# A change to a kernel

A Trainium2 kernel in raw Bass. Each change is traced through the code before it is run; then its result is given, and at the end why.

## The inputs

From the reference program:

~~~python
D_MODEL = 2048
BATCH = 1
SEQ = 512
DEPTH = 1
D_MIX = D_MODEL
N_MIXERS = 4
D_GROUP = D_MIX // N_MIXERS
HEAD_DIM = 128
N_HEADS = D_GROUP // HEAD_DIM
CHUNK = 128
CONV_WIDTH = 3
POOL_WINDOWS = (2, 4, 8, 16)
N_POOL = len(POOL_WINDOWS)
D_IN_PROJ = D_GROUP + 2 * D_GROUP + 3 * D_GROUP + D_GROUP
N_EXPERT_GROUPS = 4
EXPERTS_PER_GROUP = 8
N_EXPERTS = N_EXPERT_GROUPS * EXPERTS_PER_GROUP
TOP_K = 2
D_EXPERT = 768
MOE_BLOCK = 128
EPS = 1e-6
kernel_name = "hybrid_fourier_sgu_conv_pool_hmoe_encoder"
_drawn_inputs = setup_inputs
def setup_inputs(seed: int = 0) -> dict:
    key = jax.random.key(seed)
    ks = jax.random.split(key, 20)
    f32 = jnp.float32
    L = DEPTH
    def nrm(k, shape, scale):
        return jax.random.normal(k, shape, f32) * scale
    return {
        "x": nrm(ks[0], (BATCH, SEQ, D_MODEL), 1.0),
        "mix_norm": 1.0 + nrm(ks[1], (L, D_MODEL), 0.02),
        "w_in": nrm(ks[2], (L, D_MODEL, D_IN_PROJ), D_MODEL ** -0.5),
        "w_fourier": nrm(ks[3], (L, D_GROUP, D_GROUP), D_GROUP ** -0.5),
        "w_spatial": nrm(ks[4], (L, N_HEADS, CHUNK, CHUNK), CHUNK ** -0.5),
        "b_spatial": 1.0 + nrm(ks[5], (L, N_HEADS, CHUNK), 0.1),
        "conv_w": nrm(ks[6], (L, CONV_WIDTH, D_GROUP), CONV_WIDTH ** -0.5),
        "w_pool": nrm(ks[7], (L, N_POOL, HEAD_DIM, HEAD_DIM), HEAD_DIM ** -0.5),
        "pool_scale": 1.0 + nrm(ks[8], (L, D_GROUP), 0.1),
        "out_norm": 1.0 + nrm(ks[9], (L, N_MIXERS, D_GROUP), 0.02),
        "w_out": nrm(ks[10], (L, D_MIX, D_MODEL), D_MIX ** -0.5),
        "ffn_norm": 1.0 + nrm(ks[11], (L, D_MODEL), 0.02),
        "w_group": nrm(ks[12], (L, D_MODEL, N_EXPERT_GROUPS), D_MODEL ** -0.5),
        "b_group": nrm(ks[13], (L, N_EXPERT_GROUPS), 0.01),
        "w_router": nrm(ks[14], (L, D_MODEL, N_EXPERTS), D_MODEL ** -0.5),
        "b_router": nrm(ks[15], (L, N_EXPERTS), 0.01),
        "w_gate": nrm(ks[16], (L, N_EXPERTS, D_MODEL, D_EXPERT), D_MODEL ** -0.5),
        "w_up": nrm(ks[17], (L, N_EXPERTS, D_MODEL, D_EXPERT), D_MODEL ** -0.5),
        "w_down": nrm(ks[18], (L, N_EXPERTS, D_EXPERT, D_MODEL), D_EXPERT ** -0.5),
        "final_norm": 1.0 + nrm(ks[19], (D_MODEL,), 0.02),
    }
def setup_inputs(seed=0):
    import zlib
    import numpy as np
    out = dict(_drawn_inputs(seed))
    spreads = {}
    factors = {'ffn_norm': 2.684, 'b_group': 5.406, 'b_router': 6.74, 'final_norm': 2.912}
    for name, (base, spread) in spreads.items():
        noise = np.random.default_rng([zlib.crc32(name.encode()), seed]).standard_normal(out[name].shape)
        drawn = base * np.exp(spread * noise) if base else spread * noise
        out[name] = __import__('jax').numpy.asarray(drawn.astype(out[name].dtype))
    for name, factor in factors.items():
        out[name] = (out[name] * factor).astype(out[name].dtype)
    return out
~~~

## The kernel

This version passes the check below. Parts that the changes do not touch are left out, as marked.

~~~python
from contextlib import ExitStack
import concourse.bass as bass
import numpy as np
from concourse import mybir
F32 = mybir.dt.float32
F32R = mybir.dt.float32r
I32 = mybir.dt.int32
U32 = mybir.dt.uint32
ALU = mybir.AluOpType
ACT = mybir.ActivationFunctionType
AX = mybir.AxisListType
P = 128
T = 512
D = 2048
DG = 512
HD = 128
NH = DG // HD
NT = T // P
KT = D // P
# ... lines 20 to 25 left out
G = 4
EG = 8
E = G * EG
DE = 768
HF = DE // 2
FT = DE // P
SLOTS = 64
NSPLIT = T // SLOTS - 1
OVER = 2 * T // SLOTS
# ... lines 35 to 40 stand in the diff
GROUPS = (0, 1, 3, 2)
FOURIER, SPATIAL, POOLING, CONV = range(4)
IN_UNITS = NCH * NU
UNITS = IN_UNITS + NT * NU
RAW = 3
QK = KT // 2
# ... lines 47 to 52 left out
C_MIX, C_OUT, C_FFN, C_SCALE, C_CONV = 0, KT, 2 * KT, 3 * KT, 3 * KT + NH
NCOL = C_CONV + 3 * NH
def build(nc, x, mix_norm, w_in, w_fourier, w_spatial, b_spatial, conv_w, w_pool, pool_scale, out_norm,
# ... lines 56 to 58 left out
    with ctx:
        def sem(name):
            return ctx.enter_context(nc.semaphore(name))
        KB = 256
        R = 32 * KB
        with ExitStack() as first:
            _, split_h, split_w0, split_w1 = [first.enter_context(nc.sbuf_tensor(f"split_{name}", [P, R], F32R))
# ... lines 66 to 68 left out
        ps = ctx.enter_context(nc.psum_tensor("banks", [P, 8, 512], F32))
        x2_dram = nc.dram_tensor("x2_rows", (T, D), F32).ap()
        def at(off, *dims):
            n = int(np.prod(dims))
            r = min(off // R, 4)
            off -= r * R
            v = regions[r][:, off:off + n]
            if len(dims) == 2:
                v = v.rearrange("p (a b) -> p a b", a=dims[0])
            if len(dims) == 3:
                v = v.rearrange("p (a b c) -> p a b c", a=dims[0], b=dims[1])
            if len(dims) == 4:
                v = v.rearrange("p (a b c d) -> p a b c d", a=dims[0], b=dims[1], c=dims[2])
            return v
        X, H, W0, W1, Z, RAWS, CD, SM = (k * KB for k in (0, 32, 64, 96, 128, 176, 200, 201))
# ... lines 84 to 97 left out
        ab = at(X + 16 * KB, NT, NH, 2 * HD)
# ... lines 99 to 116 left out
        ones = at(o, P); o += P
        before = at(o, P); o += P
        rstd_x = at(o, T)
        tokens = at(o, T)
        wr = at(o, KT, G + E); o += KT * (G + E)
        cols = at(o, NCOL); o += NCOL
        bias36 = at(o, G + E); o += G + E
        lg = at(o, NT, G + E); o += NT * (G + E)
        gain_pk = at(o, KT); o += KT
        edges = at(o, NH, 2, PAD); o += NH * 2 * PAD
        iota = at(o, P); o += P
        stat = at(o, 24); o += 24
        part = at(o, NT, 4); o += 4 * NT
        eps = at(o, 1); o += 1
# ... lines 131 to 136 stand in the diff
        slot = at(o, NT, 2); o += NA
        gidx = [at(o + k, 1).bitcast(U32) for k in (0, 1)]; o += 2
        planned = at(o, 2, 6); o += 12
        over_f = at(o, OVER + 1); o += OVER + 1
# ... lines 141 to 151 left out
        pick = at(W0 + 28 * KB, NA, P)
        hTe = at(W1 + 24 * KB, KT, SLOTS)
        act = at(W1 + 28 * KB, HF)
        aT = at(W1 + 28 * KB + HF, HF // P, P)
# ... lines 156 to 162 stand in the diff
        Q = at(o, NT, E); o += NT * E
        t1 = at(o, NT, E); o += NT * E
        les = at(o, NT, EG); o += NT * EG
        les2 = at(o, NT, EG); o += NT * EG
        r8 = at(o, NT, EG); o += NT * EG
        oh = at(o, 2, NT, EG); o += 2 * NT * EG
        ohg = at(o, NT, G); o += NT * G
        lgm = at(o, NT, G); o += NT * G
        r4 = at(o, NT, G); o += NT * G
        v4 = at(o, 12, NT); o += 12 * NT
        extra = at(o, E); o += E
        over_end = at(o, E); o += E
        over_v = at(o, E); o += E
        assert o <= Z, (o, Z)
        split_cmp = at(W0 + 24 * KB, E, NSPLIT)
        id_cmp = at(W0 + 26 * KB, OVER, E)
        zero32 = at(W0 + 25 * KB, E)
        def slot_of(n):
            return n if n <= RING else (n - RING - 1) % RING
        def y_rows(y, b, c):
            g = b ^ c
            return y[c][g * SLOTS:(g + 1) * SLOTS, :].rearrange("p (a b) -> p a b", a=2)
# ... lines 185 to 187 left out
        wg_v = w_gate[0].rearrange("e (p k) n -> e p k n", k=KT)
        wu_v = w_up[0].rearrange("e (p k) n -> e p k n", k=KT)
# ... lines 190 to 204 left out
        consts = sem("consts")
# ... lines 206 to 212 left out
        ab_ps, ab_stored = sem("ab_ps"), sem("ab_stored")
# ... lines 214 to 223 left out
        xo_ps, x2_stored = sem("xo_ps"), sem("x2_stored")
        x2_sq, x2_rms = sem("x2_sq"), sem("x2_rms")
        x2_saved = [sem("x2_saved0"), sem("x2_saved1")]
        xt_ps, xt_stored = sem("xt_ps"), sem("xt_stored")
# ... lines 228 to 234 stand in the diff
        silu_ready, act_ready = sem("silu_ready"), sem("act_ready")
        at_ps, at_ready = sem("at_ps"), sem("at_ready")
        tokens_ready = sem("tokens_ready")
        m_hi_ready, m_lo_ready, back_ready = sem("m_hi_ready"), sem("m_lo_ready"), sem("back_ready")
# ... lines 239 to 247 left out
        def _(sp):
# ... lines 249 to 258 left out
            def x_columns(j, first, last):
                sp.dma_start(x_sb[:, :, first:last], x_v[:, :, first:last]).then_inc(x_landed[j], 16)
# ... lines 261 to 273 left out
            sp.dma_start(bsp, b_spatial.to_broadcast([P, NH, P])).then_inc(mixw_landed, 16)
# ... lines 275 to 283 left out
            sp.dma_start(wr[:, :, 0:G], w_group[0].rearrange("(k p) n -> p k n", p=P)).then_inc(router_landed, 16)
            sp.dma_start(wr[:, :, G:], w_router[0].rearrange("(k p) n -> p k n", p=P)).then_inc(router_landed, 16)
            sp.dma_start(bias36[:, 0:G], b_group.to_broadcast([P, G])).then_inc(router_landed, 16)
            sp.dma_start(bias36[:, G:], b_router.to_broadcast([P, E])).then_inc(router_landed, 16)
# ... lines 288 to 296 left out
            def weight(expert, part, slot, landed):
                if part < 4:
                    src = (wg_v, wu_v)[part // 2]
                    q = part % 2
                    sp.dma_start(ring_gu[slot], src[expert, :, q * QK:(q + 1) * QK, :]).then_inc(landed, 16)
                else:
                    sp.dma_start(ring_down[slot], wdn_v[expert, part - 4]).then_inc(landed, 16)
# ... lines 304 to 314 left out
            sp.wait_ge(y_normed, KT)
# ... lines 316 to 345 left out
            with sp.If(n_over > 0):
                with sp.Fori(0, OVER_PAIRS) as j:
                    for b in (0, 1):
                        expert = sp.value_load(over_i[0:1, bass.ds(j * 2 + b, 1)], min_val=0, max_val=E - 1)
                        for part in range(PARTS):
                            done = j * (2 * PARTS) + (TILES + PARTS * b)
                            sp.wait_ge(tile_used, done if part < PARTS - 1 else done + 1)
# ... lines 353 to 359 left out
        def _(pool):
            n = 0
            def made(ins):
                nonlocal n
                n += 1
                ins.then_inc(consts, 1)
                pool.wait_ge(consts, n)
            g = nc.gpsimd
            made(g.memset(ident, 0.0))
            made(g.affine_select(out=ident, in_=ident, compare_op=ALU.not_equal, fill=1.0, base=0,
                                 pattern=[[-1, P]], channel_multiplier=1))
            made(g.memset(eps, EPS))
            made(g.memset(ones, 1.0))
            def split_low(u):
                pool.wait_ge(w_hi_ready, UK + u)
                g.tensor_tensor(w_lo[u % 2], raw[u % RAW], w_hi[u % 2].bitcast(F32), ALU.subtract).then_inc(w_ready, 1)
            for kk in range(UK):
                pool.wait_ge(w_hi_ready, kk + 1)
                g.tensor_tensor(w_lo[0][:, kk, :], raw[0][:, kk, :], w_hi[0][:, kk, :].bitcast(F32), ALU.subtract)\
# ... lines 379 to 383 left out
            made(g.memset(mean_w, 1.0 / DG))
            made(g.affine_select(out=before, in_=ones, compare_op=ALU.is_gt, fill=0.0, base=0,
                                 pattern=[[1, P]], channel_multiplier=-1))
            made(g.iota(iota.rearrange("p (h a b) -> p h a b", h=2, a=8), [[SLOTS, 2], [1, 8], [8, 8]], 0, 0,
                        allow_small_or_imprecise_dtypes=True))
            made(g.iota(pri4, [[-1, G]], G, 0, allow_small_or_imprecise_dtypes=True))
            made(g.iota(pri8, [[-1, EG]], EG, 0, allow_small_or_imprecise_dtypes=True))
            split_low(5)
            made(g.iota(e64, [[SLOTS, E]], 0, 0, allow_small_or_imprecise_dtypes=True))
            made(g.iota(thr, [[SLOTS, NSPLIT]], SLOTS, 0, allow_small_or_imprecise_dtypes=True))
            made(g.iota(nums, [[1, OVER]], 0, 0, allow_small_or_imprecise_dtypes=True))
            made(g.iota(asg[:, :, :, 0], [[P, NT], [0, 2]], -NOBODY, 1, allow_small_or_imprecise_dtypes=True))
            def sum_squares(nth, m):
                pool.wait_ge(sq_ready, NH * nth + m + 1)
                g.tensor_tensor(sq[nth][:, 0, :], sq[nth][:, 0, :], sq[nth][:, m, :], ALU.add).then_inc(sq_summed, 1)
# ... lines 399 to 404 stand in the diff
            pool.wait_ge(logits_ps, 4 * NT)
            g.iota(tokens, [[1, T]], -NOBODY, 0, allow_small_or_imprecise_dtypes=True).then_inc(tokens_ready, 1)
# ... lines 407 to 413 stand in the diff
                                     bounds_check=T - 1, oob_is_err=False)\
                    .then_inc(rows_gathered, 16)
            pool.wait_ge(w_used, UNITS)
            g.memset(hg, 0.0).then_inc(rows_cleared, 1)
# ... lines 418 to 420 left out
            for i in range(PAIRS):
                gather(i, first=(i == 0))
# ... lines 423 to 429 left out
        def _(ae):
            a = nc.scalar
            def rows_in(first, src):
                ae.dma_start(rows[first - KT:first - KT + src.shape[0]], src).then_inc(rows_landed, 16)
            for half, landed in ((slice(0, 2), raw0_landed), (slice(2, 4), raw_landed[0])):
                if half.start == 0:
                    ae.dma_start(rows_mix, mix_norm[0].rearrange("(r c) -> r c", c=P)).then_inc(mix_landed, 16)
                ae.dma_start(raw[0][:, half, :], win_v[:, half, 0:DG]).then_inc(landed, 16)
# ... lines 438 to 443 left out
            ae.dma_start(gain_pk, ffn_norm[0].rearrange("(p k) -> p k", k=KT)).then_inc(gain_landed, 16)
            ae.wait_ge(consts, 3)
# ... lines 446 to 451 left out
            def square_x(t):
# ... lines 453 to 456 left out
                a.activation(junk, x_sb[:, t, :], ACT.Square, accum_out=stat[:, t:t + 1]).then_inc(x_sq, 1)
# ... lines 458 to 463 left out
            a.activation(stat[:, 4:8], stat[:, 0:4], ACT.Sqrt, bias=eps, scale=1.0 / D).then_inc(x_rms, 1)
# ... lines 465 to 477 left out
            def rms(nth, bank):
# ... lines 479 to 497 left out
            for m in range(NH):
                ae.wait_ge(pool_ps, m + 1)
                a.activation(yT[:, 12 + m, :], ps[:, m, :], ACT.Copy, scale=cols[:, C_SCALE + m:C_SCALE + m + 1])\
                    .then_inc(pool_stored, 1)
            squares(POOLING, 3, pool_stored, 0)
            rms(POOLING, 4)
# ... lines 504 to 507 left out
            rms(CONV, 0)
            split_high(CONV)
            def square_x2(n, t):
# ... lines 511 to 514 left out
                a.activation(junk2[j % 2], x_sb[:, t, n * 512:(n + 1) * 512], ACT.Square,
                             accum_out=part[:, t, n:n + 1]).then_inc(x2_sq, 1)
# ... lines 517 to 525 left out
                for t in range(NT):
                    store_xt(n, t)
            for t in range(NT):
                square_x2(3, t)
# ... lines 530 to 539 stand in the diff
                    g = b ^ c
                    a.activation(y_rows(m_hi, b, c), ps[g * SLOTS:(g + 1) * SLOTS, 6:8, :], ACT.Copy)\
                        .then_inc(m_hi_ready, 1)
            def silu(e, i, b, s):
                ae.wait_ge(tile_used, e * PARTS + 2)
                ae.wait_ge(plan_read, i * 9 + 9)
                a.activation(act, ps[:, 0, 0:HF], ACT.Silu, scale=planned[:, s, 3 + 2 * b:4 + 2 * b]).then_inc(silu_ready, 1)
# ... lines 547 to 566 left out
            for t in range(NT):
                ae.wait_ge(comb_added, 4 * E - 6 + 2 * t)
                a.activation(junk3[t], x_sb[:, t, :], ACT.Square, accum_out=stat[:, t:t + 1]).then_inc(f_sq, 1)
                ae.wait_ge(f_sq, t + 1)
                a.activation(stat[:, NT + t:NT + t + 1], stat[:, t:t + 1], ACT.Sqrt, bias=eps, scale=1.0 / D)\
                    .then_inc(f_rms, 1)
        @block.tensor
        def _(pe):
            t_ = nc.tensor
            pe.wait_ge(consts, 2)
            pe.wait_ge(mix_landed, 16)
            t_.transpose(ps[:, 3, 0:KT], rows_mix, ident[0:KT, 0:KT]).then_inc(cols_ps, 1)
# ... lines 579 to 624 left out
            pe.wait_ge(ht_lo, KT - 2)
# ... lines 626 to 630 left out
            t_.transpose(ps[:, 5, 0:NCOL - KT], rows[0:NCOL - KT], ident[0:NCOL - KT, 0:NCOL - KT]).then_inc(cols_ps, 1)
            pe.wait_ge(ht_lo, KT)
            w_in_unit(3)
            z_parity = z_four.rearrange("p h (a i r) -> p h a i r", a=2, r=2)
            def head_dft(s):
# ... lines 636 to 641 left out
                mm.then_inc(ab_ps, 1)
            def seq_dft(h, bank):
                for r in (0, 1):
                    half = ps[:, bank, r * (T // 2):(r + 1) * (T // 2)]
# ... lines 646 to 667 left out
            def mean_square(nth, bank):
                if nth < CONV:
                    pe.wait_ge(sq_summed, 3 * nth + 3)
                    t_.matmul(ps[:, bank, :], mean_w, sq[nth][:, 0, :], start=True, stop=True).then_inc(ms_ps, 1)
# ... lines 672 to 727 left out
            pe.wait_ge(consts, 5)
# ... lines 729 to 736 left out
            for m in range(NH):
                pe.wait_ge(pooled, m + 1)
                t_.matmul(ps[:, m, :], wp[:, m, :], z_pool[:, m, :], start=True, stop=True).then_inc(pool_ps, 1)
# ... lines 740 to 754 left out
            def out_unit(u):
# ... lines 756 to 763 left out
                else:
                    if n == 0:
                        pe.wait_ge(y_lo_split, KT)
# ... lines 767 to 776 left out
            def transpose_x2(n, t):
                pe.wait_ge(x2_stored, NT * n + t + 1)
                for k in range(4):
                    c = n * 512 + k * P
                    mm = t_.transpose(ps[:, xt_bank(n) + t, k * P:(k + 1) * P], x_sb[:, t, c:c + P], ident)
                mm.then_inc(xt_ps, 1)
            def router(n, t):
                pe.wait_ge(xt_stored, NT * n + t + 1)
                for k in range(4):
                    mm = t_.matmul(ps[:, xt_bank(n) + t, 0:G + E], x2T[:, t, k, :], wr[:, 4 * n + k, :],
# ... lines 787 to 793 left out
            for n in (1, 2, 3):
                if n == 1:
                    pe.wait_ge(rms_ready, 4)
                else:
                    pe.wait_ge(logits_added, n - 1)
# ... lines 799 to 807 left out
                out_unit(u + 2)
                if n == 3:
                    pe.wait_ge(logits_added, 3)
                out_unit(u + 3)
# ... lines 812 to 824 stand in the diff
            def transpose_rows(i, b):
                pe.wait_ge(rows_gathered, i * 16 + 16)
                pe.sem_inc(turns, 1)
                r = slice(b * SLOTS, (b + 1) * SLOTS)
                by_k = hg[r, :].rearrange("p (c k) -> p k c", k=KT)
# ... lines 830 to 836 stand in the diff
                    pe.wait_ge(back_ready, i * 2 + 2)
                for c in (0, 1):
                    if t:
                        pe.wait_ge(comb_added, i * 8 + (2 * t - 1 + c))
                    for n in (0, 1):
                        for y in (m_hi, m_lo):
                            mm = t_.matmul(ps[:, 2 + 2 * c + n, :], back[c][:, t * P:(t + 1) * P],
                                           y[c][:, n * 512:(n + 1) * 512], start=(y is m_hi), stop=(y is m_lo))
                    mm.then_inc(comb_ps, 1)
            def gate_up(part, slot):
                u, q = divmod(part, 2)
                for kk in range(QK):
                    k = q * QK + kk
                    for h in (0, 1):
                        mm = t_.matmul(ps[h * SLOTS:(h + 1) * SLOTS, u, 0:HF], hTe[:, k, :],
                                       ring_gu[slot][:, kk, h * HF:(h + 1) * HF],
                                       start=(k == 0), stop=(k == KT - 1))
                mm.then_inc(tile_used, 1)
            def transpose_act(e):
                pe.wait_ge(act_ready, e + 1)
                by_row = act.rearrange("p (c j) -> p j c", j=DK)
                for j in range(DK):
                    mm = t_.transpose(ps[:, 4, j * P:(j + 1) * P], by_row[:, j, :], ident)
                mm.then_inc(at_ps, 1)
                pe.wait_ge(at_ready, e + 1)
            def down(b, part, slot):
                q = part - 4
                for kk in range(DK):
                    for n in (0, 1):
                        for c in (0, 1):
                            g = b ^ c
                            mm = t_.matmul(ps[g * SLOTS:(g + 1) * SLOTS, 6 + n, :], aT[:, kk, q * SLOTS:(q + 1) * SLOTS],
                                           ring_down[slot][:, kk, (2 * c + n) * 512:(2 * c + n + 1) * 512],
                                           start=(q == 0 and kk == 0), stop=(q == 1 and kk == DK - 1))
                mm.then_inc(tile_used, 1)
            def landed(n):
# ... lines 873 to 886 stand in the diff
                if i:
                    pe.wait_ge(comb_added, 8 * (i - 1) + 4 * b + 4)
                if not b:
                    if i + 1 < PAIRS:
                        plan(i + 1)
                    transpose_rows(i, 1)
# ... lines 893 to 897 left out
                for part in (4, 5):
                    down(b, part, landed(n + part))
            for t in range(NT):
                combine(PAIRS - 1, t)
            n_over = pe.value_load(over_i[0:1, OVER:OVER + 1], min_val=0, max_val=OVER)
            with pe.If(n_over > 0):
                with pe.Fori(PAIRS, PAIRS + OVER_PAIRS) as i:
                    pe.wait_ge(comb_added, i * 8)
# ... lines 906 to 912 stand in the diff
                                pe.wait_ge(m_lo_ready, i * 4 + 2 * b)
                            pe.wait_ge(over_landed[part], i * 32 + (16 * (b + 1) - 32 * PAIRS))
                            if part < 4:
                                gate_up(part, part % RING)
                            else:
                                down(b, part, part % RING)
                    pe.wait_ge(plan_read, i * 9 + 9)
# ... lines 920 to 924 left out
        def _(ve):
            v = nc.vector
            done = 0
            def then(ins):
                nonlocal done
                done += 1
                ins.then_inc(dve_done, 1)
                ve.wait_ge(dve_done, done)
            ve.wait_ge(cols_ps, 1)
            v.tensor_copy(cols[:, 0:KT], ps[:, 3, 0:KT]).then_inc(cols_ready, 1)
            ve.wait_ge(cols_ready, 1)
            def low_h(k):
                ve.wait_ge(ht_hi, k + 1)
                v.scalar_tensor_tensor(h_lo[:, k, :], ps[:, 4 + k % 4, :], cols[:, C_MIX + k:C_MIX + k + 1],
                                       h_hi[:, k, :].bitcast(F32), ALU.mult, ALU.subtract).then_inc(ht_lo, 1)
# ... lines 940 to 949 left out
            def store_z(c):
                for m in range(NH):
                    chunk_done(c, m)
                    v.tensor_tensor(zT[c][:, m, :], ps[:, 4 * (c % 2) + m, :], rstd_x, ALU.mult).then_inc(z_stored, 1)
# ... lines 954 to 971 left out
            v.reciprocal(stat[:, 8:12], stat[:, 4:8]).then_inc(x_rinv, 1)
# ... lines 973 to 977 left out
            v.tensor_copy(cols[:, KT:], ps[:, 5, 0:NCOL - KT]).then_inc(cols_ready, 1)
# ... lines 979 to 982 left out
            def store_ab(s):
                ve.wait_ge(ab_ps, s + 1)
# ... lines 985 to 987 left out
            def store_ft(h):
# ... lines 989 to 992 left out
                v.tensor_tensor(fT[:, h, 0:T // 2], ps[:, bank, 0:T // 2], fT[:, h, T // 2:], ALU.add).then_inc(ft_even, 1)
# ... lines 994 to 1019 left out
            for h in range(NH):
                ve.wait_ge(mix_ps, h + 1)
                by_chunk = ps[:, h, :].rearrange("p (n q) -> p n q", n=NT)
                v.tensor_tensor(yT[:, 4 + h, :].rearrange("p (n q) -> p n q", n=NT), by_chunk,
                                bsp[:, h:h + 1, :].to_broadcast([P, NT, P]), ALU.add).then_inc(mix_biased, 1)
            for h in range(NH):
                ve.wait_ge(mix_biased, h + 1)
                ve.wait_ge(u_gelu, h + 1)
                v.tensor_tensor(yT[:, 4 + h, :], yT[:, 4 + h, :], z_u[:, h, :], ALU.mult).then_inc(mix_stored, 1)
# ... lines 1029 to 1033 left out
            def pool_windows(g, w):
# ... lines 1035 to 1051 left out
                v.scalar_tensor_tensor(z, src[:, o:o + T], 1.0 / w, z, ALU.mult, ALU.subtract).then_inc(pooled, 1)
            def normalize(nth):
                ve.wait_ge(rms_ready, nth + 1)
                then(v.reciprocal(rstd[nth % 2], rstd[nth % 2]))
                for m in range(NH):
                    k = GROUPS[nth] * NH + m
                    v.scalar_tensor_tensor(yT[:, k, :], yT[:, k, :], cols[:, C_OUT + k:C_OUT + k + 1],
                                           rstd[nth % 2], ALU.mult, ALU.mult).then_inc(y_normed, 1)
# ... lines 1060 to 1065 left out
            def convolve(m):
# ... lines 1067 to 1071 left out
                v.tensor_tensor(rc[:, m, :], conv_t, rstd_x, ALU.mult).then_inc(conv_ready, 1)
# ... lines 1073 to 1103 left out
            for m in range(NH):
                chunk_done(6, m)
                v.tensor_tensor(yT[:, 8 + m, :], ps[:, m, :], rc[:, m, :], ALU.mult).then_inc(z_stored, 1)
# ... lines 1107 to 1113 left out
            def add_x(n, t):
# ... lines 1115 to 1119 left out
                v.tensor_tensor(tile, ps[:, 4 * ((n + 1) % 2) + t, :], tile, ALU.add).then_inc(x2_stored, 1)
            def add_logits(n):
                ve.wait_ge(logits_ps, NT * (n + 1))
                got = ps[:, xt_bank(n):xt_bank(n) + NT, 0:G + E]
                if n == 0:
                    v.tensor_copy(lg, got).then_inc(logits_added, 1)
                else:
                    ve.wait_ge(logits_added, n)
                    v.tensor_tensor(lg, got, lg, ALU.add).then_inc(logits_added, 1)
            for n in range(NT):
# ... lines 1130 to 1137 left out
                if n == 0:
                    ve.wait_ge(router_landed, 64)
                    v.tensor_tensor(wr, wr, cols[:, C_FFN:C_FFN + KT].rearrange("p (a b) -> p a b", b=1)
                                    .to_broadcast([P, KT, G + E]), ALU.mult).then_inc(wr_scaled, 1)
                split_high(u + 2)
                split_high(u + 3)
                add_logits(n)
                if u + 4 < UNITS:
# ... lines 1146 to 1163 stand in the diff
            then(v.tensor_tensor(ohg, lgg, over_last(col(0), NT, G), ALU.is_ge))
            then(v.tensor_tensor(r4, ohg, pri4.rearrange("p (a b) -> p a b", a=1).to_broadcast([P, NT, G]), ALU.mult))
            then(v.tensor_reduce(v4[:, 1, :], r4, AX.X, ALU.max))
            then(v.tensor_tensor(ohg, r4, over_last(col(1), NT, G), ALU.is_equal))
            ohg_b = ohg.rearrange("p a (b c) -> p a b c", c=1).to_broadcast([P, NT, G, EG])
            then(v.tensor_tensor(prod, lg[:, :, G:].rearrange("p a (b c) -> p a b c", b=G), ohg_b, ALU.mult))
            then(v.tensor_reduce(les, prod.rearrange("p a b c -> p a c b"), AX.X, ALU.add))
            pri8_b = pri8.rearrange("p (a b) -> p a b", a=1).to_broadcast([P, NT, EG])
            cur = les
            for k in (0, 1):
                m = 2 + 2 * k
                then(v.tensor_reduce(v4[:, m, :], cur, AX.X, ALU.max))
                then(v.tensor_tensor(r8, cur, over_last(col(m), NT, EG), ALU.is_ge))
                then(v.tensor_tensor(r8, r8, pri8_b, ALU.mult))
                then(v.tensor_reduce(v4[:, m + 1 if k == 0 else 6, :], r8, AX.X, ALU.max))
                then(v.tensor_tensor(oh[:, k], r8, over_last(col(m + 1 if k == 0 else 6), NT, EG), ALU.is_equal))
                if k == 0:
                    then(v.scalar_tensor_tensor(les2, oh[:, 0], -BIG, les, ALU.mult, ALU.add))
                    cur = les2
            v.tensor_tensor(v4[:, 5, :], v4[:, 4, :], v4[:, 2, :], ALU.subtract).then_inc(exp_in, 1)
            for k in (0, 1):
                then(v.tensor_tensor(full[:, k].rearrange("p a (b c) -> p a b c", b=G),
# ... lines 1186 to 1192 stand in the diff
            then(v.reciprocal(v4[:, 10, :], v4[:, 9, :]))
            then(v.tensor_tensor(asg[:, :, 0, 1], v4[:, 10, :], stat[:, 20:24], ALU.mult))
# ... lines 1195 to 1230 stand in the diff
                v.tensor_scalar(gidx[0], ps[:, 5, 0:1], float(NOBODY), None, ALU.add).then_inc(plan_read, 1)
                for b, here, there in ((0, low, high), (1, high, low)):
                    v.tensor_copy(planned[here, s, 2 + 2 * b:4 + 2 * b], ps[here, 5, 1:3]).then_inc(plan_read, 1)
                    v.tensor_copy(planned[there, s, 2 + 2 * b:4 + 2 * b], ps[here, 5, 1:3]).then_inc(plan_read, 1)
                    v.tensor_copy(planned[here, s, 0:1], ps[here, 5, 0:1]).then_inc(plan_read, 1)
                    v.tensor_copy(planned[there, s, 1:2], ps[here, 5, 0:1]).then_inc(plan_read, 1)
            def make_back(i, s):
                ve.wait_ge(tokens_ready, 1)
                ve.wait_ge(plan_read, i * 9 + 9)
                for c in (0, 1):
                    v.tensor_scalar(back[c], tokens, planned[:, s, c:c + 1], None, ALU.is_equal).then_inc(back_ready, 1)
            def add_rows(i, t):
                for c in (0, 1):
                    ve.wait_ge(comb_ps, i * 8 + (2 * t + c + 1))
                    tile = x_sb[:, t, c * 1024:(c + 1) * 1024].rearrange("p (a b) -> p a b", a=2)
                    v.tensor_tensor(tile, ps[:, 2 + 2 * c:4 + 2 * c, :], tile, ALU.add).then_inc(comb_added, 1)
            def store_low(e, b):
                for c in (0, 1):
                    g = b ^ c
                    ve.wait_ge(m_hi_ready, e * 2 + (c + 1))
                    v.tensor_tensor(y_rows(m_lo, b, c), ps[g * SLOTS:(g + 1) * SLOTS, 6:8, :],
                                    y_rows(m_hi, b, c).bitcast(F32), ALU.subtract).then_inc(m_lo_ready, 1)
            def activate(e, i, b, s):
                ve.wait_ge(tile_used, e * PARTS + 4)
                ve.wait_ge(silu_ready, e + 1)
                ve.wait_ge(plan_read, i * 9 + 9)
# ... lines 1257 to 1272 stand in the diff
                                 nums.rearrange("p (a b) -> p a b", b=1).to_broadcast([P, OVER, E]), ALU.is_le))
            then(v.tensor_reduce(over_f[:, 0:OVER], id_cmp, AX.X, ALU.add))
            then(v.tensor_scalar(over_f[:, 0:OVER], over_f[:, 0:OVER], float(E - 1), None, ALU.min))
            then(v.tensor_copy(over_f[:, OVER:], over_end[:, E - 1:E]))
# ... lines 1277 to 1318 left out
            for t in range(NT):
                ve.wait_ge(f_rms, t + 1)
                v.reciprocal(stat[:, 8 + t:9 + t], stat[:, NT + t:NT + t + 1]).then_inc(f_rinv, 1)
                ve.wait_ge(f_rinv, t + 1)
                v.scalar_tensor_tensor(x_sb[:, t, :], x_sb[:, t, :], stat[:, 8 + t:9 + t], final_row,
                                       ALU.mult, ALU.mult).then_inc(out_ready, 1)
_INS = ["x", "mix_norm", "w_in", "w_fourier", "w_spatial", "b_spatial", "conv_w", "w_pool", "pool_scale", "out_norm",
        "w_out", "ffn_norm", "w_group", "b_group", "w_router", "b_router", "w_gate", "w_up", "w_down", "final_norm"]
def tables():
# ... lines 1328 to 1332 left out
    scale = 1.0 / np.sqrt(T * HD)
# ... lines 1334 to 1356 left out
~~~

## The check

Each version is built for the chip and then run in the instruction-level simulator with its race detector on. The run must end, and the outputs must be finite and agree with the reference within bounds. A version can fail by a data race, a semaphore race, a deadlock, NaN or inf, wrong values, a read of memory that it has not written, or a refusal by the build. The simulator fills memory that was never written with NaN and refuses most reads of bytes that still belong to an earlier tile. The race detector takes semaphore waits and drains, with what follows from them, as order. Queue order serves between TensorE's matmuls and transposes, except in the row-tile case below; on another engine it does not order a compute instruction's write after an earlier compute instruction's read, whatever the distance. It also counts as data races, when nothing orders them, two engines on one PSUM bank and 32-partition quadrant, reads included; two matmuls from different row tiles of one tiling mode into one bank and quadrant; and two Pool instructions in which different Q7 cores both read or both write the same 16 partitions, the cores being counted from each operand's start partition. A wait on an engine's compute instruction covers its earlier compute instructions. Most reads of SBUF or PSUM bytes last written under another tensor's name are refused, padding included.

## Change 1, to the kernel above

~~~diff
--- before.py
+++ after.py
@@ -35,6 +35,7 @@
 NA = 2 * NT
 BIG = 1e30
 NOBODY = 4096
+FAR = 8192.0
 UK = 4
 NU = KT // UK
 CHUNKS = (0, 2, 1, 6, 4, 5, 3)
@@ -131,6 +132,7 @@
         pri4 = at(o, G); o += G
         pri8 = at(o, EG); o += EG
         e64 = at(o, E); o += E
+        e64_next = at(CD + P, E)
         thr = at(o, NSPLIT); o += NSPLIT
         nums = at(o, OVER); o += OVER
         asg = at(o, NT, 2, 3); o += NA * 3
@@ -156,7 +158,9 @@
         junk3 = [at(Z + t * 8 * KB, D) for t in range(NT)]
         o = W1 + 24 * KB
         prod = at(o, NT, G, EG); o += NT * E
-        both = at(o, NT, 2, E); o += NT * 2 * E
+        both = at(o, 2, NT, E); o += NT * 2 * E
+        lg_bias = at(o, NT, G + E); o += NT * (G + E)
+        slot_far = at(o, 2, NT); o += NA
         full = at(o, 2, NT, E); o += 2 * NT * E
         A = at(o, NT, E); o += NT * E
         tot = at(o, NT, E); o += NT * E
@@ -228,7 +232,7 @@
         wr_scaled, logits_ps, logits_added = sem("wr_scaled"), sem("logits_ps"), sem("logits_added")
         exp_in, exp_out, routed = sem("exp_in"), sem("exp_out"), sem("routed")
         counted, over_ready = sem("counted"), sem("over_ready")
-        pick_ready, plan_ps, plan_read = sem("pick_ready"), sem("plan_ps"), sem("plan_read")
+        half_ready, pick_ready, plan_ps, plan_read = sem("half_ready"), sem("pick_ready"), sem("plan_ps"), sem("plan_read")
         slots_shifted = sem("slots_shifted")
         rows_gathered, rows_cleared = sem("rows_gathered"), sem("rows_cleared")
         hte_ps, hte_ready = sem("hte_ps"), sem("hte_ready")
@@ -399,6 +403,9 @@
                 pool.wait_ge(sq_summed, 3 * nth + m)
             for u in range(6, UNITS):
                 split_low(u)
+                if u == 12:
+                    pool.wait_ge(ab_ps, NT)
+                    made(g.iota(e64_next, [[SLOTS, E]], SLOTS, 0, allow_small_or_imprecise_dtypes=True))
                 if u in (16, 17, 24):
                     for m in (1, 2, 3):
                         sum_squares((16, 17, 24).index(u), m)
@@ -407,7 +414,7 @@
             def gather(i, first=False):
                 pool.wait_ge(plan_read, i * 9 + 1)
                 if not first:
-                    pool.wait_ge(hte_ps, i * 2)
+                    pool.wait_ge(hte_ps, i * 4)
                 pool.sem_inc(turns, 1)
                 g.indirect_dma_start(out=hg, out_offset=None, in_=x2_dram,
                                      in_offset=bass.IndirectOffsetOnAxis(ap=gidx[0], axis=0),
@@ -530,10 +537,13 @@
                 store_xt(3, t)
             ae.wait_ge(x2_rms, 1)
             a.activation(stat[:, 16:20], stat[:, 12:16], ACT.Sqrt, bias=eps, scale=1.0 / D).then_inc(x2_rms, 1)
+            ae.wait_ge(x2_rms, 3)
             ae.wait_ge(exp_in, 1)
-            a.activation(lgm, lgm, ACT.Exp).then_inc(exp_out, 1)
+            for t in range(NT):
+                a.activation(lgm[:, t, :], lgm[:, t, :], ACT.Exp, scale=stat[:, 20 + t:21 + t]).then_inc(exp_out, 1)
             ae.wait_ge(exp_in, 2)
-            a.activation(v4[:, 5, :], v4[:, 5, :], ACT.Exp).then_inc(exp_out, 1)
+            for t in range(NT):
+                a.activation(v4[:, 5, t:t + 1], v4[:, 5, t:t + 1], ACT.Exp, scale=stat[:, 20 + t:21 + t]).then_inc(exp_out, 1)
             def store_high(e, i, b):
                 ae.wait_ge(tile_used, e * PARTS + PARTS)
                 for c in (0, 1):
@@ -812,13 +822,26 @@
             transpose_x2(3, NT - 1)
             router(3, NT - 2)
             router(3, NT - 1)
+            pe.wait_ge(consts, 13)
+            by_tile = ps[:, 6, 0:NT * E].rearrange("p (t e) -> p t e", t=NT)
+            t_.matmul(by_tile, ones[0:1, :], e64[0:1, :].rearrange("p (t e) -> p t e", t=1).to_broadcast([1, NT, E]),
+                      start=True, stop=False)
             pe.wait_ge(routed, 1)
-            t_.matmul(ps[:, 0, 0:NT * E], before, A.rearrange("p a b -> p (a b)"), start=True, stop=True)
-            t_.matmul(ps[:, 1, 0:NT * E], ones, A.rearrange("p a b -> p (a b)"), start=True, stop=True)\
-                .then_inc(counted, 1)
-            def plan(i):
-                pe.wait_ge(pick_ready, i + 1)
+            flat = A.rearrange("p a b -> p (a b)")
+            for n in range(1, NT):
+                t_.matmul(ps[:, 6, n * E:NT * E], ones, flat[:, 0:(NT - n) * E], start=False, stop=False)
+            t_.matmul(ps[:, 6, 0:NT * E], before, flat, start=False, stop=True).then_inc(counted, 1)
+            for t in range(NT):
+                mm = t_.matmul(ps[:, 7, 0:E], ones, A[:, t, :], start=(t == 0), stop=(t == NT - 1))
+            mm.then_inc(counted, 1)
+            def plan(i, first=False):
+                if first:
+                    pe.wait_ge(half_ready, 1)
+                else:
+                    pe.wait_ge(pick_ready, i + 1)
                 for j in range(NA):
+                    if first and j == NA // 2:
+                        pe.wait_ge(pick_ready, 1)
                     mm = t_.matmul(ps[:, 5, 0:3], pick[:, j, :], asg[:, j // 2, j % 2, :],
                                    start=(j == 0), stop=(j == NA - 1))
                 mm.then_inc(plan_ps, 1)
@@ -830,7 +853,8 @@
                 for k in range(KT):
                     c = (k % 8) * SLOTS
                     mm = t_.transpose(ps[:, 2 + k // 8, c:c + SLOTS], by_k[:, k, :], ident[r, r])
-                mm.then_inc(hte_ps, 1)
+                    if k % 8 == 7:
+                        mm.then_inc(hte_ps, 1)
             def combine(i, t):
                 if t == 0:
                     pe.wait_ge(m_lo_ready, i * 4 + 4)
@@ -873,14 +897,15 @@
                 s = slot_of(n)
                 pe.wait_ge(tile_landed[s], 16 if n <= RING else 16 * ((n - 1) // RING + 1))
                 return s
-            plan(0)
+            plan(0, True)
             pe.wait_ge(plan_read, 9)
             transpose_rows(0, 0)
             for e in range(E):
                 i, b = divmod(e, 2)
                 n = e * PARTS
-                pe.wait_ge(hte_ready, e + 1)
                 for part in range(4):
+                    if part < 2:
+                        pe.wait_ge(hte_ready, 2 * e + part + 1)
                     gate_up(part, landed(n + part))
                     if i and part in ((0, 1) if b else (1, 2)):
                         combine(i - 1, 2 * b + (part if b else part - 1))
@@ -906,7 +931,7 @@
                     plan(i)
                     for b in (0, 1):
                         transpose_rows(i, b)
-                        pe.wait_ge(hte_ready, i * 2 + (b + 1))
+                        pe.wait_ge(hte_ready, i * 4 + (2 * b + 2))
                         for part in range(PARTS):
                             if part == 4:
                                 transpose_act(i * 2 + b)
@@ -1146,18 +1171,21 @@
                     split_high(u + 4)
             ve.wait_ge(x2_sq, 4 * NT)
             v.tensor_reduce(stat[:, 12:16], part, AX.X, ALU.add).then_inc(x2_rms, 1)
+            ve.wait_ge(x2_rms, 2)
+            rms = stat[:, 16:20].rearrange("p (a b) -> p a b", b=1)
+            then(v.tensor_tensor(lg_bias, bias36.rearrange("p (a b) -> p a b", a=1).to_broadcast([P, NT, G + E]),
+                                 rms.to_broadcast([P, NT, G + E]), ALU.mult))
+            ve.wait_ge(logits_added, 3)
+            then(v.tensor_tensor(lg, lg, lg_bias, ALU.add))
+            v.reciprocal(stat[:, 20:24], stat[:, 16:20]).then_inc(x2_rms, 1)
             add_logits(3)
-            ve.wait_ge(x2_rms, 2)
-            then(v.reciprocal(stat[:, 20:24], stat[:, 16:20]))
             def col(n):
                 return v4[:, n, :].rearrange("p (a b) -> p a b", b=1)
             def over_last(ap, *shape):
                 return ap.to_broadcast([P, *shape])
             ve.wait_ge(logits_added, 4)
-            ve.wait_ge(consts, 13)
+            ve.wait_ge(consts, 14)
             inv_rms = stat[:, 20:24].rearrange("p (a b) -> p a b", b=1)
-            then(v.tensor_tensor(lg, lg, inv_rms.to_broadcast([P, NT, G + E]), ALU.mult))
-            then(v.tensor_tensor(lg, lg, bias36.rearrange("p (a b) -> p a b", a=1).to_broadcast([P, NT, G + E]), ALU.add))
             lgg = lg[:, :, 0:G]
             then(v.tensor_reduce(v4[:, 0, :], lgg, AX.X, ALU.max))
             v.tensor_tensor(lgm, lgg, over_last(col(0), NT, G), ALU.subtract).then_inc(exp_in, 1)
@@ -1186,7 +1214,7 @@
                                      oh[:, k].rearrange("p a (b c) -> p a b c", b=1).to_broadcast([P, NT, G, EG]),
                                      ohg_b, ALU.mult))
             v.tensor_tensor(A, full[:, 0], full[:, 1], ALU.add).then_inc(routed, 1)
-            ve.wait_ge(exp_out, 2)
+            ve.wait_ge(exp_out, 2 * NT)
             then(v.tensor_reduce(v4[:, 7, :], lgm, AX.X, ALU.add))
             then(v.tensor_scalar(v4[:, 8, :], v4[:, 5, :], 1.0, None, ALU.add))
             then(v.tensor_tensor(v4[:, 9, :], v4[:, 7, :], v4[:, 8, :], ALU.mult))
@@ -1195,36 +1223,24 @@
             then(v.tensor_tensor(asg[:, :, 1, 1], asg[:, :, 0, 1], v4[:, 5, :], ALU.mult))
             then(v.tensor_copy(asg[:, :, :, 2], inv_rms.to_broadcast([P, NT, 2])))
             ve.wait_ge(counted, 1)
-            then(v.tensor_copy(tot.rearrange("p a b -> p (a b)"), ps[:, 1, 0:NT * E]))
-            for t in range(1, NT):
-                then(v.tensor_tensor(tot[:, t, :], tot[:, t - 1, :], tot[:, t, :], ALU.add))
-            then(v.tensor_copy(Q.rearrange("p a b -> p (a b)"), ps[:, 0, 0:NT * E]))
-            then(v.tensor_tensor(Q[:, 1:NT, :], Q[:, 1:NT, :], tot[:, 0:NT - 1, :], ALU.add))
-            then(v.tensor_tensor(split_cmp, tot[:, NT - 1, :].rearrange("p (a b) -> p a b", b=1)
-                                 .to_broadcast([P, E, NSPLIT]),
-                                 thr.rearrange("p (a b) -> p a b", a=1).to_broadcast([P, E, NSPLIT]), ALU.is_gt))
-            then(v.tensor_reduce(extra, split_cmp, AX.X, ALU.add))
-            then(v.memset(zero32, 0.0))
-            then(v.tensor_tensor_scan(over_end, zero32, extra, 0.0, ALU.add, ALU.add))
-            then(v.tensor_tensor(over_v, over_end, extra, ALU.subtract))
-            then(v.tensor_scalar(over_v, over_v, float(SLOTS), float(SLOTS * (E - 1)), ALU.mult, ALU.add))
-            then(v.tensor_tensor(over_v, over_v, e64, ALU.subtract))
-            then(v.tensor_scalar(t1, Q, float(SLOTS), None, ALU.is_ge))
-            then(v.tensor_tensor(t1, t1, over_v.rearrange("p (a b) -> p a b", a=1).to_broadcast([P, NT, E]), ALU.mult))
-            then(v.tensor_tensor(Q, Q, t1, ALU.add))
-            then(v.tensor_tensor(Q, Q, e64.rearrange("p (a b) -> p a b", a=1).to_broadcast([P, NT, E]), ALU.add))
-            for k in (0, 1):
-                then(v.tensor_tensor(full[:, k], full[:, k], Q, ALU.mult))
-                then(v.tensor_reduce(slot[:, :, k], full[:, k], AX.X, ALU.add))
-            def compare():
-                v.tensor_tensor(pick, iota.rearrange("p (a b) -> p a b", a=1).to_broadcast([P, NA, P]),
-                                slot.rearrange("p a (b c) -> p (a b) c", c=1).to_broadcast([P, NA, P]),
-                                ALU.is_equal).then_inc(pick_ready, 1)
+            rank = ps[:, 6, 0:NT * E].rearrange("p (t e) -> p t e", t=NT)
+            next_first = e64_next.rearrange("p (a b) -> p a b", a=1).to_broadcast([P, NT, E])
+            then(v.tensor_tensor(t1, rank, next_first, ALU.is_ge))
+            then(v.scalar_tensor_tensor(Q, t1, FAR, rank, ALU.mult, ALU.add))
+            def per_choice(of):
+                return of.rearrange("p (k a) b -> p k a b", k=1).to_broadcast([P, 2, NT, E])
+            then(v.tensor_tensor(both, full, per_choice(Q), ALU.mult))
+            then(v.tensor_reduce(slot.rearrange("p a k -> p k a"), both, AX.X, ALU.add))
+            def compare(first, last, ready):
+                n = last - first
+                v.tensor_tensor(pick[:, first:last], iota.rearrange("p (a b) -> p a b", a=1).to_broadcast([P, n, P]),
+                                slot.rearrange("p a (b c) -> p (a b) c", c=1)[:, first:last].to_broadcast([P, n, P]),
+                                ALU.is_equal).then_inc(ready, 1)
             def next_compare(i):
                 ve.wait_ge(plan_ps, i)
                 v.tensor_scalar(slot, slot, -float(2 * SLOTS), None, ALU.add).then_inc(slots_shifted, 1)
                 ve.wait_ge(slots_shifted, i)
-                compare()
+                compare(0, NA, pick_ready)
             def read_plan(i, s):
                 ve.wait_ge(plan_ps, i + 1)
                 low, high = slice(0, SLOTS), slice(SLOTS, 2 * SLOTS)
@@ -1257,16 +1273,31 @@
                 v.scalar_tensor_tensor(act, ps[:, 1, 0:HF], planned[:, s, 2 + 2 * b:3 + 2 * b], act, ALU.mult, ALU.mult)\
                     .then_inc(act_ready, 1)
             def store_rows_T(e):
-                ve.wait_ge(hte_ps, e + 1)
-                v.tensor_tensor(hTe.rearrange("p (a b) c -> p a b c", a=2),
-                                ps[:, 2:4, :].rearrange("p a (b c) -> p a b c", c=SLOTS),
-                                gain_pk.rearrange("p (a b c) -> p a b c", a=2, c=1).to_broadcast([P, 2, KT // 2, SLOTS]),
-                                ALU.mult).then_inc(hte_ready, 1)
+                for half in (0, 1):
+                    ve.wait_ge(hte_ps, e * 2 + (half + 1))
+                    k = slice(half * 8, half * 8 + 8)
+                    v.tensor_tensor(hTe[:, k, :], ps[:, 2 + half, :].rearrange("p (b c) -> p b c", c=SLOTS),
+                                    gain_pk[:, k].rearrange("p (b c) -> p b c", c=1).to_broadcast([P, 8, SLOTS]),
+                                    ALU.mult).then_inc(hte_ready, 1)
             def store_at(e):
                 ve.wait_ge(at_ps, e + 1)
                 v.tensor_copy(aT.rearrange("p a b -> p (a b)"), ps[:, 4, 0:HF]).then_inc(at_ready, 1)
-            compare()
+            compare(0, NA // 2, half_ready)
+            compare(NA // 2, NA, pick_ready)
+            ve.wait_ge(counted, 2)
+            then(v.tensor_tensor(split_cmp, ps[:, 7, 0:E].rearrange("p (a b) -> p a b", b=1).to_broadcast([P, E, NSPLIT]),
+                                 thr.rearrange("p (a b) -> p a b", a=1).to_broadcast([P, E, NSPLIT]), ALU.is_gt))
+            then(v.tensor_reduce(extra, split_cmp, AX.X, ALU.add))
+            then(v.memset(zero32, 0.0))
+            then(v.tensor_tensor_scan(over_end, zero32, extra, 0.0, ALU.add, ALU.add))
             read_plan(0, 0)
+            then(v.tensor_tensor(over_v, over_end, extra, ALU.subtract))
+            then(v.tensor_scalar(over_v, over_v, float(SLOTS), float(SLOTS * (E - 1)) - FAR, ALU.mult, ALU.add))
+            then(v.tensor_tensor(over_v, over_v, e64, ALU.subtract))
+            then(v.tensor_tensor(t1, t1, over_v.rearrange("p (a b) -> p a b", a=1).to_broadcast([P, NT, E]), ALU.mult))
+            then(v.tensor_tensor(both, full, per_choice(t1), ALU.mult))
+            then(v.tensor_reduce(slot_far, both, AX.X, ALU.add))
+            then(v.tensor_tensor(slot, slot, slot_far.rearrange("p k a -> p a k"), ALU.add))
             next_compare(1)
             ve.wait_ge(gain_landed, 16)
             then(v.tensor_tensor(id_cmp, over_end.rearrange("p (a b) -> p a b", a=1).to_broadcast([P, OVER, E]),
~~~

### Trace

1. Hunks in order.
- `FAR` and `e64_next` at `CD + P` are added.
- `both` is reshaped, and `lg_bias` and `slot_far` join the scratch at `W1 + 24 * KB`.
- Semaphore `half_ready` is added.
- Pool writes `e64_next` after `ab_ps` 4. The gather wait becomes `i * 4`.
- ACT performs eight scaled Exps.
- PE forms ranks in bank 6 and totals in bank 7, and `plan(0)` runs in two halves. `hte_ps` steps once per half.
- The main-loop `hte_ready` wait is split over parts 0 and 1, and the overflow wait is rescaled.
- DVE folds the bias in before the last logits, compares in halves, computes overflow after plan 0, and stores `hTe` in halves.

2. Space. `prod` takes 128 floats, `both` 256, `lg_bias` 144, `slot_far` 8, `full` 256, and `A`, `tot`, `Q`, `t1` 512. That makes 1304. `les`, `les2`, `r8` add 96, `oh` 64, three group arrays 48, `v4` 48, three expert rows 96. The total is 1656 of 2048, so the assertion holds. `split_cmp` takes 32 × 7 = 224 floats and ends before `zero32`.

3. Is `e64_next` visible? Counting `made`: ident 2, eps 3, ones 4, mean_w 5, before 6, iota 7, pri4 8, pri8 9, e64 10, thr 11, nums 12, asg 13, `e64_next` 14. DVE waits for 14 and PE for 13, which covers `ones`, `before` and `e64`. Columns CD+128 to CD+159 fit the 256-float CD area. The wait on `ab_ps` 4 covers the four `head_dft` calls. The placement of those calls among the input units, and the other tenants of CD, are left out.

4. Bias and rms. `x2_rms` goes 1 (DVE), 2 (ACT), 3 (DVE reciprocal). DVE waits for 2 before reading `stat[:, 16:20]`, and ACT waits for 3 before scaling by `stat[:, 20:24]`. `lg` becomes raw + bias·rms, whose ordering equals that of the scaled logits because rms is positive. Exp then multiplies the difference by 1/rms. DVE's later read of `stat[:, 20:24]` follows `exp_out` 8, which follows ACT's wait on `x2_rms` 3. That order is sound.

5. Does `lg_bias` land on live bytes? It is written after all 16 `x2_sq`, hence after the last output matmul, so a buffer that those matmuls read there is finished. Router reads of `x2T` may still run, and the placement of `x2T` is left out.

6. Does the early matmul hit a bank in use? It writes bank 6 before `routed`. `add_x(3, t)` reads banks 0 to 3. `xt_bank(3)` is not printed. If it is 0, bank 6 last held logits 2, which PE has waited for through `logits_added` 3. If it is 4, DVE may still be reading it. The printed waits for n = 2 and n = 3 fit the parity form, but the line is unseen.

7. Rank arithmetic. The first matmul starts bank 6 with 64e in all 128 columns. n = 1 adds tiles 0..2 into tiles 1..3, n = 2 adds tiles 0..1 into 2..3, and n = 3 adds tile 0 into tile 3. Tile 3 therefore receives tiles 2, 1 and 0. `before` adds the in-tile prefix. Only the first matmul has `start=True`, as the Trainium skill's PSUM page requires for one accumulation group. The K=1 and K=128 operands both start at row 0.

8. Slots. `rank >= 64(e+1)` marks overflow. These get +8192, so plan 0 (iota 0..127) never picks them. Later `t1 * over_v` carries `64*31 - 8192 - e64` plus 64 per earlier overflow block, and the sum equals the old slot. `full` is no longer overwritten, so the second product is valid. `t1` and `rank` each put at most one tensor in PSUM.

9. `compare(0, 4, half_ready)` and `compare(4, 8, pick_ready)` match PE's wait at j = 4. The slot update follows `plan_ps` 1 inside `read_plan`, and PE reached that only after `pick_ready`, so the write after the compare's read is ordered. Bank 7 is read after `counted` 2. Banks 6 and 7 are next written by `down`, behind `act_ready`.

10. Half counts. For e = 0, `hte_ps` gives 1 and 2. For e = 3, DVE waits for 7 and 8 and PE for 7 then 8. For e = 31, PE waits for 63 then 64. Gather(1) waits for 4. Overflow i = 16, b = 0 waits for 66. All agree. Part 0 reads k 0..7 and part 1 reads k 8..15, so `hTe` data is ready.

11. The old wait also freed banks 2 and 3. Does the split one? Take e = 3, i = 1, b = 1. PE waits for `hte_ready` 7, meaning only the bank 2 half has been read. It then issues `gate_up(0)`. The condition `part in ((0, 1) if b ...)` then calls `combine(0, 2)`. That writes `ps[:, 2 + 2 * c + n, :]`, so c = 0, n = 1 is bank 3. The wait for `hte_ready` 8, covering DVE's read of `ps[:, 2 + half, :]` at half = 1, comes only at part 1.

12. Can another wait close this? `combine(0, 2)` waits for `comb_added` 3 and 4. PE already waited for `comb_added` 4 before `transpose_rows(1, 1)`, so both precede that store. The `m_lo_ready` wait applies only at t = 0. `landed` concerns DMA. `at_ready` 3, for e = 2, would cover it only if DVE issues `store_rows_T(3)` before `store_at(2)`, and that loop is in lines left out. If `store_at` comes first, nothing orders the bank 3 read and write. For b = 0, combine runs after part 1 and is covered.

13. Weighing. Arithmetic, counts and space close. The removed second-half guard before `combine(i - 1, 2)` is the strongest fault, with the early bank 6 matmul behind it. The first depends on the hidden DVE order. Serving `store_at` first, since PE is waiting for it, is a natural order. The forecast leans to a data race on PSUM bank 3, with real uncertainty.

Verdict before the run: it fails with a data race (chance of passing: 45 in 100).

### Result

The version failed with a data race.

~~~text
PsumBankConflict: PSUM bank conflict (core 0): PE WRITE(banks) and the earlier DVE READ(banks) both use PSUM bank 3, partitions 0-31, and nothing orders them: the earlier instruction is DVE instruction #337 and engine PE is only synchronized with DVE instructions through #336.
Prior Instruction I-9884 : DVE TensorTensor wait:S[hte_ps]>=8 out=[dt.float32@region_w1_set+6656:[[8192, 128], [1, 512]]] in=[dt.float32@banks_set+1536:[[4096, 128], [1, 512]], dt.float32@region_rest_set+20028:[[20432, 128], [1, 8], [0, 64]]] op=AluOpType.mult  update:S[hte_ready]++1
Current Instruction I-4627 :  PE Matmult out=[dt.float32@banks_set+1536:[[4096, 128], [1, 512]]] in=[dt.float32r@split_w0_set+512:[[8192, 128], [1, 512]], dt.float32r@split_w0_set+4352:[[8192, 128], [1, 128]]] start_tensor_calc=True stop_tensor_calc=False tile_size=(128, 128) tile_position=(0, 0) 
~~~

## Trying a fix

Step 11 found this fault. DVE instruction #337, with `hte_ps` >= 8, is the half 1 store of e = 3; the PE Matmult writes bank 3 in `combine(0, 2)`. PE knows DVE only through #336. A repair must wait for `hte_ready` 8 before that combine.

~~~diff
--- before.py
+++ after.py
@@ -909,4 +909,6 @@
                     gate_up(part, landed(n + part))
                     if i and part in ((0, 1) if b else (1, 2)):
+                        if part == 0:
+                            pe.wait_ge(hte_ready, 2 * e + 2)
                         combine(i - 1, 2 * b + (part if b else part - 1))
                 if i:
~~~

For odd e the wait reaches `2 * e + 2` before the part 0 combine; for even e, part 1 already waits for it. `gate_up(0)` still starts after one half. PE has issued both `hte_ps` steps by then, and DVE puts nothing between its two stores, so no deadlock should follow. The overflow loop waits for both halves. The remaining risk is a later fault in left-out overflow or final lines, which this race may have hidden. Chance of passing: 88 in 100.

The patched version passed the check.

The run confirms the patch in the simulator's check; the patched version was not run on a chip. The patch cures the fault. It gives up one overlap: with i above 0 and b = 1, `combine(i - 1, 2)` can no longer start before the second half is stored. The wait need not come before the whole combine, as the text before the run has it: placed before the first matmul into bank 3 it would also order the pair, since the first half's wait already covers the read of bank 2. Part 0 of `gate_up` still starts after one half. The printed lines show no other place to mend.

## Why change 1 failed

The deciding rule is in the Trainium skill's PSUM page: a TensorE write and a VectorE read in one bank and quadrant must be kept apart by a semaphore. Before the change, `pe.wait_ge(hte_ready, e + 1)` followed one read of both banks, so it ordered every later write to either.

A real overlap raises `PSUM_COLLISION` and spoils the read, and a matmul landing first would overwrite the transposed rows. The 16 matmuls of `gate_up(0)` come between, so timing may hide it on some runs.

The trace in hindsight. The forecast was right, and step 11 decided it. Step 12 correctly named `at_ready` 3 as a wait that could have ordered the pair, under a condition on the DVE loop in left-out lines. The message's bound at #336 settles that nothing later was covered.

Step 6's doubt about bank 6 rested on the unprinted `xt_bank`. The patched version keeps that early matmul and passed, and the race detector would have counted an unordered DVE read of bank 6 as a race. Steps 3 and 5 also left placements in CD and of `x2T` open, and those are unchanged in the patched version.

To carry over. When one wait that followed a read of two PSUM banks is split into two, list every write, between the new waits, to the bank whose read only the later wait covers, on each branch, and not only the consumers of the data that was copied out.
